# A change to a kernel

A Trainium2 kernel in raw Bass. Each change is traced through the code before it is run; then its result is given, and at the end why.

## The inputs

From the reference program:

~~~python
D_MODEL = 1024
BATCH = 1
SEQ = 1024
DEPTH = 1
DEC_BATCH = 8
DEC_SEQ = 4
PAST_LEN = 8192
PAGE_SIZE = 128
D_MIX = D_MODEL
D_POOL = D_MIX // 2
POOL_WINDOWS = (2, 4, 8, 16)
POOL_GROUP = D_POOL // len(POOL_WINDOWS)
POOL_STATE = max(POOL_WINDOWS) - 1
D_CONV = D_MIX - D_POOL
CONV_WIDTH = 31
CONV_STATE = CONV_WIDTH - 1
D_IN = D_POOL + 2 * D_CONV
D_PLE = 256
N_KEYS = 128
N_EXPERTS = N_KEYS * N_KEYS
PEER_HEADS = 8
PEER_TOPK = 16
D_KEY = 256
D_HALF = D_KEY // 2
TOK_BLOCK = 128
EPS = 1e-6
kernel_name = 'hymba_pool_conformer_peer_decoder_step'
_drawn_inputs = setup_inputs
def setup_inputs(seed: int = 0) -> dict:
    key = jax.random.key(seed)
    ks = jax.random.split(key, 32)
    nrm = lambda k, shape, s: jax.random.normal(k, shape, jnp.float32) * s
    gain = lambda k, shape: 1.0 + 0.05 * jax.random.normal(k, shape, jnp.float32)
    return {
        'x_prompt': nrm(ks[0], (BATCH, SEQ, D_MODEL), 1.0),
        'x_sample': nrm(ks[1], (DEC_BATCH, DEC_SEQ, D_MODEL), 1.0),
        'state_pool': nrm(ks[2], (DEPTH, DEC_BATCH, POOL_STATE, D_POOL), 1.0),
        'state_conv': nrm(ks[3], (DEPTH, DEC_BATCH, CONV_STATE, D_CONV), 0.5),
        'p_prompt': nrm(ks[4], (DEPTH, BATCH, SEQ, D_PLE), 1.0),
        'p_sample': nrm(ks[5], (DEPTH, DEC_BATCH, DEC_SEQ, D_PLE), 1.0),
        'g_mix': gain(ks[6], (DEPTH, D_MODEL)),
        'w_in': nrm(ks[7], (DEPTH, D_MODEL, D_IN), D_MODEL ** -0.5),
        'w_pool': nrm(ks[8], (DEPTH, len(POOL_WINDOWS), POOL_GROUP, POOL_GROUP), POOL_GROUP ** -0.5),
        'pool_scale': gain(ks[9], (DEPTH, D_POOL)),
        'w_dw': nrm(ks[10], (DEPTH, CONV_WIDTH, D_CONV), CONV_WIDTH ** -0.5),
        'b_dw': nrm(ks[11], (DEPTH, D_CONV), 0.02),
        'ln_g': gain(ks[12], (DEPTH, D_CONV)),
        'ln_b': nrm(ks[13], (DEPTH, D_CONV), 0.02),
        'w_out': nrm(ks[14], (DEPTH, D_MIX, D_MODEL), D_MIX ** -0.5),
        'g_ffn': gain(ks[15], (DEPTH, D_MODEL)),
        'w_q': nrm(ks[16], (DEPTH, D_MODEL, PEER_HEADS * D_KEY), D_MODEL ** -0.5),
        'sub_keys': nrm(ks[17], (DEPTH, PEER_HEADS, 2, N_KEYS, D_HALF), D_HALF ** -0.5),
        'u_tab': nrm(ks[18], (DEPTH, N_EXPERTS, D_MODEL), D_MODEL ** -0.5),
        'v_tab': nrm(ks[19], (DEPTH, N_EXPERTS, D_MODEL), 0.5),
        'g_ple': gain(ks[20], (DEPTH, D_MODEL)),
        'w_ple_gate': nrm(ks[21], (DEPTH, D_MODEL, D_MODEL), D_MODEL ** -0.5),
        'w_ple_proj': nrm(ks[22], (DEPTH, D_PLE, D_MODEL), D_PLE ** -0.5),
        'g_final': gain(ks[23], (D_MODEL,)),
    }
def setup_inputs(seed=0):
    import zlib
    import numpy as np
    out = dict(_drawn_inputs(seed))
    spreads = {}
    factors = {'ln_b': 3.036, 'g_ple': 7.688}
    for name, (base, spread) in spreads.items():
        noise = np.random.default_rng([zlib.crc32(name.encode()), seed]).standard_normal(out[name].shape)
        drawn = base * np.exp(spread * noise) if base else spread * noise
        out[name] = __import__('jax').numpy.asarray(drawn.astype(out[name].dtype))
    for name, factor in factors.items():
        out[name] = (out[name] * factor).astype(out[name].dtype)
    return out
~~~

## The kernel

This version passes the check below. Parts that the changes do not touch are left out, as marked.

~~~python
from contextlib import ExitStack
import concourse.bass as bass
from concourse import mybir
ALU = mybir.AluOpType
ACT = mybir.ActivationFunctionType
AX_X = mybir.AxisListType.X
F32 = mybir.dt.float32
F32R = mybir.dt.float32r
U32 = mybir.dt.uint32
P = 128
D = 1024
DC = D // P
SEQ = 1024
DEC_B, DEC_S = 8, 4
TS = DEC_B * DEC_S
T = SEQ + TS
NTH = 3
TH = T // NTH
NT = SEQ // P + 1
LAST = SEQ - 2 * TH
D_HALF_MIX = 512
MC = D_HALF_MIX // P
# ... lines 23 to 27 left out
HEADS = 8
TOPK = 16
NKEYS = 128
EPS = 1e-6
NEG = -3.0e38
GROUP = 4
SUPER = 4
BLOCK_T = 32
VEC = {"g_mix": 0, "g_ffn": 8, "g_ple": 16, "g_final": 24, "pool_scale": 32, "b_dw": 36, "ln_g": 40, "ln_b": 44}
NVEC = 48
class Chain:
    def __init__(self, eng, sem):
        self.eng, self.sem, self.n = eng, sem, 0
    def restart(self):
        self.eng.sem_clear(self.sem)
        self.n = 0
    def step(self, ins):
        self.n += 1
        ins.then_inc(self.sem, 1)
        self.eng.wait_ge(self.sem, self.n)
ENDED = []
class Phase:
    def __init__(self, nc, name):
        self.nc, self.name, self.ctx = nc, name, ExitStack()
# ... lines 52 to 56 left out
    def sb(self, name, shape, dt=F32):
        return self.ctx.enter_context(self.nc.sbuf_tensor(f"{self.name}_{name}", shape, dt))
    def ps(self, name, shape):
        return self.ctx.enter_context(self.nc.psum_tensor(f"{self.name}_{name}", shape, F32))
    def sem(self, name):
        s = self.ctx.enter_context(self.nc.semaphore(f"{self.name}_{name}"))
        ENDED.append(s)
        return s
    def sems(self, name, n):
        return [self.sem(f"{name}{i}") for i in range(n)]
    def block(self):
        return self.ctx.enter_context(self.nc.Block())
def start_free(eng, sems):
    for s in sems:
        eng.sem_inc(s, 1)
def thirds(ap):
    return ap.rearrange("p (a b) -> p a b", a=NTH)
def flat(ap):
    return ap.rearrange("p a b -> p (a b)")
def flat4(ap):
    return ap.rearrange("p a b c -> p (a b) c")
def load_inputs(nc, io, M):
    with Phase(nc, "ld") as ph:
# ... lines 80 to 95 left out
        sq_used, order = ph.sems("sq_used", 2), ph.sem("order")
        block = ph.block()
        xp = io["x_prompt"][0].rearrange("(n p) d -> n p d", p=P)
        @block.sync
        def _(sp):
            with sp.Fori(0, SEQ // P // 2) as n:
                for b in range(2):
                    sp.wait_ge(x_out[b], n + 1)
                    sp.dma_start(xin[b][:, :], xp[bass.ds(2 * n + b, 1), :, :].rearrange("a p d -> p (a d)")).then_inc(x_in[b], 16)
            sp.dma_start(xlast[:, :], io["x_sample"].rearrange("b s d -> (b s) d")).then_inc(xlast_in, 16)
# ... lines 106 to 168 left out
        def _(dve):
# ... lines 170 to 186 left out
            nc.vector.tensor_copy(flat(M.pool_pre[:, :, :]), small[1][:, 0:480]).then_inc(small_out, 1)
# ... lines 188 to 192 left out
            nc.vector.tensor_copy(M.taps[:, :, TAPS:TAPS + 1], M.vec[:, VEC["b_dw"]:VEC["b_dw"] + MC].rearrange(
                "p (c k) -> p c k", k=1))
class SquareSum:
    def __init__(self, nc, ph, M, buffers):
        self.nc, self.M, self.buffers = nc, M, buffers
# ... lines 198 to 203 stand in the diff
        act.nop()
        self.nc.scalar.activation(self.buffers[b][:, :].rearrange("p (o t) -> p o t", o=1), self.M.hT[:, bass.ds(i, 1), :],
                                  ACT.Square).then_inc(self.squared, 1)
    def add(self, dve, i, b):
        dve.wait_ge(self.squared, i + 1)
# ... lines 209 to 218 stand in the diff
        summed, rooted, inverted = ph.sem("summed"), ph.sem("rooted"), ph.sem("inverted")
        scaled, rounded, split, pool_split = ph.sem("scaled"), ph.sem("rounded"), ph.sem("split"), ph.sem("pool_split")
        spilled = ph.sem("spilled")
# ... lines 222 to 227 stand in the diff
        @block.scalar
        def _(act):
            for th in range(NTH):
                act.wait_ge(summed, th + 1)
                nc.scalar.activation(std[:, th * TH:(th + 1) * TH], mean[:, th, 0:TH], ACT.Sqrt,
                                     bias=M.eps[:, 0:1]).then_inc(rooted, 1)
            for c in range(DC):
                act.wait_ge(scaled, c + 1)
                nc.scalar.copy(hi[:, c, :], x[c % NB][:, :]).then_inc(rounded, 1)
        @block.tensor
        def _(pe):
            for th in range(NTH):
                nc.tensor.matmul(mean[:, th, 0:TH], M.mean_d[:, :], M.total[:, th * TH:(th + 1) * TH],
                                 start=True, stop=True).then_inc(summed, 1)
        @block.gpsimd
        def _(pool):
            for c in on_pool:
# ... lines 245 to 250 stand in the diff
                dve.wait_ge(rooted, th + 1)
                nc.vector.reciprocal(rstd[:, th * TH:(th + 1) * TH], std[:, th * TH:(th + 1) * TH]).then_inc(inverted, 1)
            dve.wait_ge(inverted, NTH)
            def free(c):
                if c in on_pool:
                    dve.wait_ge(pool_split, sum(k <= c for k in on_pool))
                else:
                    dve.wait_ge(split, sum(k not in on_pool for k in range(c + 1)))
            def subtract(c):
                if c not in on_pool:
                    dve.wait_ge(rounded, c + 1)
# ... lines 262 to 272 left out
def three_pass(nc, out, w_hi, w_lo, x_hi, x_lo, th, first=True, final=True):
    cols = slice(th * TH, (th + 1) * TH)
    for c in range(DC):
        nc.tensor.matmul(out, w_hi[:, c, :], x_hi[:, c, cols], start=(first and c == 0), stop=False)
        nc.tensor.matmul(out, w_hi[:, c, :], x_lo[:, c, cols], start=False, stop=False)
        last = nc.tensor.matmul(out, w_lo[:, c, :], x_hi[:, c, cols], start=False, stop=(final and c == DC - 1))
    return last
def mixer(nc, io, M):
    with Phase(nc, "mx") as ph:
        raw = [ph.sb(f"raw{k}", [P, DC, P]) for k in range(2)]
# ... lines 283 to 297 left out
        w_split = ph.sems("w_split", 2)
        w_used = ph.sems("w_used", 2)
        sigmoid, gated, conved, moved = ph.sem("sigmoid"), ph.sem("gated"), ph.sem("conved"), ph.sem("moved")
        saved = ph.sem("saved")
        third_done, third_out = ph.sem("third_done"), ph.sem("third_out")
        order, order_s = ph.sem("order"), ph.sem("order_s")
# ... lines 304 to 306 left out
        block = ph.block()
# ... lines 308 to 387 left out
        def _(dve):
# ... lines 389 to 391 left out
            with dve.Fori(0, MC) as c:
# ... lines 393 to 409 left out
                for k in range(TAPS):
                    src, src_s = ufull[:, k:k + SEQ], ufull_s[:, :, k:k + DEC_S]
# ... lines 412 to 426 left out
            for g, w in enumerate(WINDOWS):
# ... lines 428 to 442 left out
                at = n - SEQ
                chain.step(nc.vector.tensor_tensor(count[:, 0:16], cur[:, at:at + 16], count[:, 0:16], ALU.mult))
                nc.vector.tensor_tensor(M.mix[:, g, 0:16], count[:, 0:16], pfull[:, g, POOL_PRE:POOL_PRE + 16], ALU.subtract)
                nc.vector.scalar_tensor_tensor(out=M.mix[:, g, 16:SEQ], in0=cur[:, at + 16:at + SEQ], scalar=1.0 / w,
                                               in1=pfull[:, g, POOL_PRE + 16:POOL_PRE + SEQ], op0=ALU.mult, op1=ALU.subtract)
                at = n_s - DEC_S
                chain.step(nc.vector.scalar_tensor_tensor(
                    out=M.mix[:, g, SEQ:T].rearrange("p (b s) -> p b s", b=DEC_B), in0=cur_s[:, :, at:n_s], scalar=1.0 / w,
                    in1=pfull_s[:, g, :, POOL_PRE:POOL_PRE + DEC_S], op0=ALU.mult, op1=ALU.subtract))
# ... lines 452 to 462 stand in the diff
        ya = ph.ps("ya", [P, NTH, 512])
        rows = ph.ps("rows", [P, 2, 512])
        wp_in, rows_turned, rows_copied, rows_out = ph.sem("wp_in"), ph.sem("rows_turned"), ph.sem("rows_copied"), ph.sem("rows_out")
# ... lines 466 to 473 stand in the diff
                (M.ulast, 0, CONV_PRE, crow, 0), (M.ulast, CONV_PRE, n_conv, crow, 1),
                (M.ulast, CONV_PRE + n_conv, n_conv, crow, 2)]
        cs = io["conv_state_sample"][0].rearrange("b s c -> (b s) c")
        dests = [io["pool_state_prompt"][0, 0], io["pool_state_sample"][0].rearrange("b s c -> (b s) c"),
                 io["conv_state_prompt"][0, 0], cs[0:n_conv, :], cs[n_conv:2 * n_conv, :]]
# ... lines 479 to 502 stand in the diff
                for th in range(NTH):
# ... lines 504 to 608 stand in the diff
                for b in range(2):
                    act.wait_ge(added[b], n + 2)
                    squares.square(act, 2 * n + b, b)
        @block.tensor
        def _(pe):
            start_free(pe, added)
            with pe.Fori(0, ws.pairs) as n:
                for b in range(2):
                    pe.wait_ge(added[b], n + 1)
                    ws.product(pe, n, b, out[b], M.x_hi, M.x_lo)
        @block.vector
        def _(dve):
            with dve.Fori(0, ws.pairs) as n:
                for b in range(2):
                    dve.wait_ge(ws.used[b], n + 2)
                    row = M.hT[:, bass.ds(2 * n + b, 1), :].rearrange("p o (a b) -> p (o a) b", a=NTH)
                    nc.vector.tensor_tensor(row, row, out[b][:, :, 0:TH], ALU.add).then_inc(added[b], 1)
                    squares.add(dve, 2 * n + b, b)
class Ranking:
    def __init__(self, nc, ph, M):
        self.nc, self.M = nc, M
        self.key_s, self.key_at = ph.sb("key_s", [P, 2, TOPK]), ph.sb("key_at", [P, 2, TOPK])
        self.cand, self.rest = ph.sb("cand", [P, TOPK, TOPK]), ph.sb("rest", [P, TOPK * TOPK])
        self.top, self.top_at = ph.sb("top", [P, TOPK]), ph.sb("top_at", [P, TOPK], U32)
        self.rank = ph.sb("rank", [P, 2, TOPK], U32)
        self.same = ph.sb("same", [P, 2, TOPK, TOPK])
        self.best, self.idx = ph.sb("best", [P, HEADS, TOPK]), ph.sb("idx", [P, 2, HEADS, TOPK])
# ... lines 636 to 664 left out
        ws = WeightStream(nc, ph, io["w_q"][0], 2 * HEADS)
# ... lines 666 to 676 left out
        q_out, third_done = ph.sem("q_out"), ph.sem("third_done")
# ... lines 678 to 680 left out
        order = ph.sem("order")
        cleared = ph.sem("cleared")
        block = ph.block()
        @block.sync
        def _(sp):
            sp.dma_start(keys[:, :, :], io["sub_keys"][0].rearrange("h s k c -> k (h s) c")).then_inc(keys_in, 16)
            ws.start(sp)
            with sp.Fori(0, ws.pairs) as n:
                for b in range(2):
                    ws.load(sp, n, b)
        @block.gpsimd
        def _(pool):
            for b in range(2):
                nc.gpsimd.memset(score[b][:, NT - 1, :], 0.0).then_inc(cleared, 1)
            with pool.Fori(0, ws.pairs) as n:
                for b in range(2):
                    ws.halve(pool, n, b)
# ... lines 698 to 777 left out
N_TILES = SEQ // P
BLOCKS = T // BLOCK_T
def hidden_and_weights(nc, io, M):
    with Phase(nc, "hw") as ph:
        raw = [ph.sb(f"raw{b}", [P, D]) for b in range(2)]
        u_hi = [ph.sb(f"uhi{b}", [P, DC, P], F32R) for b in range(2)]
        u_lo = [ph.sb(f"ulo{b}", [P, DC, P], F32R) for b in range(2)]
        hid = [ph.sb(f"hid{b}", [P, T]) for b in range(2)]
# ... lines 786 to 794 left out
        hid_ps = ph.ps("hid", [P, NTH, 512])
# ... lines 796 to 800 left out
        third_done, third_out = ph.sem("third_done"), ph.sem("third_out")
        hid_stored, hid_free = ph.sems("hid_stored", 2), ph.sems("hid_free", 2)
        one_made = ph.sems("one_made", SLOTS)
        w_done, hi_out, w_out, w_stored = ph.sems("w_done", 2), ph.sems("hi_out", 2), ph.sems("w_out", 2), ph.sems("w_stored", 2)
        shifted, exped, probed, picks_turned = ph.sem("shifted"), ph.sem("exped"), ph.sem("probed"), ph.sem("picks_turned")
        order = ph.sem("order")
        block = ph.block()
# ... lines 808 to 812 left out
        def _(sp):
            start_free(sp, (u_turned, u_turned))
            with sp.Fori(0, NKEYS // 2) as n:
                for b in range(2):
                    sp.wait_ge(u_turned, 2 * n + b + 1)
                    sp.dma_start(raw[b][:, :], u_rows[bass.ds(2 * n + b, 1), :, :].rearrange("a p d -> p (a d)")).then_inc(u_in[b], 16)
            sp.wait_ge(u_turned, NKEYS + 1)
            sp.dma_start(raw[0][:, :], u_rows[0]).then_inc(u_in[0], 16)
# ... lines 821 to 921 left out
        def _(dve):
# ... lines 923 to 942 left out
            def one_hots(k, n):
                cur, t0 = curs[k % 2], k * 2 * GROUP
                chain.step(nc.vector.tensor_copy(cur[:, :, :], picks[:, :, t0:t0 + 2 * GROUP]))
                for g in range(GROUPS_A_CHUNK):
# ... lines 947 to 949 left out
                    for t in range(GROUP):
                        at = g * GROUP + t
# ... lines 952 to 991 left out
def combine(nc, io, M):
    with Phase(nc, "cb") as ph:
        raw = [ph.sb(f"raw{b}", [P, D]) for b in range(2)]
        v_hi = [ph.sb(f"vhi{b}", [P, SUPER, D], F32R) for b in range(2)]
        v_lo = [ph.sb(f"vlo{b}", [P, SUPER, D], F32R) for b in range(2)]
        c_hi = [ph.sb(f"chi{b}", [P, SUPER, T], F32R) for b in range(2)]
        c_lo = [ph.sb(f"clo{b}", [P, SUPER, T], F32R) for b in range(2)]
# ... lines 999 to 1005 stand in the diff
        squared, summed = ph.sem("squared"), ph.sem("summed")
        block = ph.block()
        v_rows = io["v_tab"][0].rearrange("(n p) d -> n p d", p=P)
        SUMS = DC * NTH
        supers = NKEYS // SUPER
        @block.sync
        def _(sp):
            start_free(sp, (v_split, v_split, c_split, c_split))
            with sp.Fori(0, supers // 2) as m:
                for b in range(2):
                    def load_third(th):
                        x = NTH * b + th
                        sp.wait_ge(c_split, 2 * NTH * m + x + 1)
                        sp.dma_start(wt[x % 2][:, :], M.weights[bass.ds(2 * m + b, 1), :, th * TH * SUPER:(th + 1) * TH * SUPER]
                                     .rearrange("a j t -> j (a t)")).then_inc(c_in[x % 2], 16)
                        sp.dma_start(hid[x % 2][:, :, :], M.hidden[bass.ds(2 * SUPER * m + SUPER * b, SUPER), :, th * TH:(th + 1) * TH]
                                     .rearrange("i j t -> j i t")).then_inc(c_in[x % 2], 16)
                    def load_v(i):
                        sp.wait_ge(v_split, 2 * SUPER * m + SUPER * b + i + 1)
                        sp.dma_start(raw[i % 2][:, :], v_rows[bass.ds(2 * SUPER * m + SUPER * b + i, 1), :, :]
                                     .rearrange("a p d -> p (a d)")).then_inc(v_in[i % 2], 16)
                    load_third(0)
                    load_v(0)
                    load_v(1)
                    load_third(1)
# ... lines 1031 to 1059 stand in the diff
                if c >= 2:
                    act.wait_ge(summed, c - 1)
                nc.scalar.activation(flat(hid[c % 2][:, 0:NTH, :]), M.hT[:, c, :], ACT.Square).then_inc(squared, 1)
        @block.tensor
        def _(pe):
            pe.sem_inc(bank_done, SUMS + 1)
            pe.sem_inc(added, 8)
# ... lines 1067 to 1075 stand in the diff
                        for i in range(SUPER):
                            nc.tensor.matmul(out, v_hi[b][:, i, ws], c_hi[b][:, i, cols], start=(i == 0), stop=False)
                            nc.tensor.matmul(out, v_hi[b][:, i, ws], c_lo[b][:, i, cols], start=False, stop=False)
                            last = nc.tensor.matmul(out, v_lo[b][:, i, ws], c_hi[b][:, i, cols], start=False, stop=(i == SUPER - 1))
                        last.then_inc(bank_done, 1)
        @block.vector
        def _(dve):
            def make(m, x):
                dve.wait_ge(c_in[x % 2], 32 * (NTH * m + x // 2 + 1))
                nc.vector.tensor_tensor(hid[x % 2][:, :, :], hid[x % 2][:, :, :],
                                        wt[x % 2][:, :].rearrange("p (t i) -> p i t", i=SUPER), ALU.mult).then_inc(c_made, 1)
            def split(m, x):
                b, th = divmod(x, NTH)
                dve.wait_ge(c_round, 2 * NTH * m + x + 1)
                nc.vector.tensor_tensor(c_lo[b][:, :, th * TH:(th + 1) * TH], hid[x % 2][:, :, :],
                                        c_hi[b][:, :, th * TH:(th + 1) * TH].bitcast(F32), ALU.subtract).then_inc(c_split, 1)
# ... lines 1092 to 1097 stand in the diff
                for r in range(SUMS):
                    th, odd = divmod(r, 6)
                    if th < NTH and odd == 0:
                        make(ahead, NTH * (1 - b) + th)
# ... lines 1102 to 1111 stand in the diff
            step(supers // 2 - 1, 0, supers // 2 - 1)
            def sum_squares(c):
                dve.wait_ge(squared, c + 1)
                sq = flat(hid[c % 2][:, 0:NTH, :])
                if c == 0:
                    nc.vector.tensor_copy(M.total[:, :], sq).then_inc(summed, 1)
                else:
                    dve.wait_ge(summed, c)
                    nc.vector.tensor_tensor(M.total[:, :], M.total[:, :], sq, ALU.add).then_inc(summed, 1)
            for r in range(SUMS):
                add(supers // 2 - 1, 1, r)
# ... lines 1123 to 1131 stand in the diff
        wp = [ph.sb(f"wp{b}", [P, KP, P]) for b in range(2)]
        sig = [ph.sb(f"sig{b}", [P, T]) for b in range(2)]
# ... lines 1134 to 1136 left out
        wp_in, proj_done, sigmoid, gated, added = ph.sems("wp_in", 2), ph.sem("proj_done"), ph.sem("sigmoid"), ph.sem("gated"), ph.sem("added")
        squares = SquareSum(nc, ph, M, sig)
        block = ph.block()
        wp_cols = io["w_ple_proj"][0].rearrange("(c p) e -> p c e", p=P)
        @block.sync
# ... lines 1142 to 1160 stand in the diff
            for r in range(NT):
                if r >= 2:
                    pe.wait_ge(p_out, r - 1)
                rows = P if r < N_TILES else TS
# ... lines 1165 to 1182 left out
        def _(act):
            for r in range(NT):
                act.wait_ge(p_turned, r + 1)
                rows = P if r < N_TILES else TS
# ... lines 1187 to 1206 left out
def normalise_and_store(nc, io, M):
    with Phase(nc, "st") as ph:
        y = [ph.sb(f"y{b}", [P, D]) for b in range(2)]
        g_row = ph.sb("g_row", [P, D])
        std, rstd = ph.sb("std", [P, NT]), ph.sb("rstd", [P, NT])
        turn = [ph.ps(f"turn{b}", [P, DC, P]) for b in range(2)]
        mean = ph.ps("mean", [P, NT])
        g_in, summed, rooted, inverted = ph.sem("g_in"), ph.sem("summed"), ph.sem("rooted"), ph.sem("inverted")
        turned, scaled, stored = ph.sem("turned"), ph.sem("scaled"), ph.sems("stored", 2)
        block = ph.block()
# ... lines 1217 to 1232 left out
        def _(act):
            act.dma_start(g_row[:, :], io["g_final"].partition_broadcast(P)).then_inc(g_in, 16)
            act.wait_ge(summed, 1)
            for rows, tiles in parts:
                nc.scalar.activation(std[0:rows, tiles], mean[0:rows, tiles], ACT.Sqrt, bias=M.eps[0:rows, 0:1]).then_inc(rooted, 1)
# ... lines 1238 to 1253 left out
        def _(sp):
            for t in range(NT):
                sp.wait_ge(scaled, t + 1)
                if t < N_TILES:
                    sp.dma_start(io["y_prompt"][0, t * P:(t + 1) * P, :], y[t % 2][:, :]).then_inc(stored[t % 2], 16)
                else:
                    sp.dma_start(io["y_sample"].rearrange("b s d -> (b s) d"), y[t % 2][0:TS, :]).then_inc(stored[t % 2], 16)
            sp.wait_ge(stored[0], 16 * ((NT + 1) // 2))
            sp.wait_ge(stored[1], 16 * (NT // 2))
# ... lines 1263 to 1266 left out
        def _(sp):
            for s in ended[0::3]:
                sp.sem_clear(s)
        @block.scalar
        def _(act):
            for s in ended[1::3]:
                act.sem_clear(s)
        @block.vector
        def _(dve):
            for s in ended[2::3]:
                dve.sem_clear(s)
# ... lines 1278 to 1280 left out
def decoder_step(nc, io):
    ENDED.clear()
    with Phase(nc, "m") as ph:
        M = Memory()
        M.hidden = nc.dram_tensor("hidden", (NKEYS, P, T), F32).ap()
        M.weights = nc.dram_tensor("weights", (NKEYS // SUPER, P, T * SUPER), F32).ap()
        M.h_spill = nc.dram_tensor("h_spill", (DC, P, T), F32).ap()
        M.ident, M.iota = ph.sb("ident", [P, P]), ph.sb("iota", [P, P])
        M.mean_d, M.mean_c = ph.sb("mean_d", [P, P]), ph.sb("mean_c", [P, P])
        M.vec = ph.sb("vec", [P, NVEC])
        M.eps = ph.sb("eps", [P, 1])
        M.pool_passed, M.dve_passed = ph.sem("pool_passed"), ph.sem("dve_passed")
        with Phase(nc, "m1") as p1:
            M.x_hi, M.x_lo = p1.sb("x_hi", [P, DC, T], F32R), p1.sb("x_lo", [P, DC, T], F32R)
            with Phase(nc, "m2") as p2:
                M.hT = p2.sb("hT", [P, DC, T])
                M.mix = p2.sb("mix", [P, DC, T])
# ... lines 1298 to 1302 left out
                with Phase(nc, "t1") as pt:
                    M.total = pt.sb("total", [P, T])
# ... lines 1305 to 1314 stand in the diff
                M.ranking = Ranking(nc, p3, M)
                key_scores(nc, io, M)
                hidden_and_weights(nc, io, M)
        with Phase(nc, "m4") as p4:
            M.hT, M.total = p4.sb("hT", [P, DC, T]), p4.sb("total", [P, T])
            clear_ended(nc, (M.pool_passed, M.dve_passed))
# ... lines 1321 to 1328 stand in the diff
         ("pool_state_sample", (1, DEC_B, POOL_PRE, D_HALF_MIX)), ("conv_state_sample", (1, DEC_B, CONV_PRE, D_HALF_MIX))]
_INS = ["x_prompt", "x_sample", "state_pool", "state_conv", "p_prompt", "p_sample", "g_mix", "w_in", "w_pool", "pool_scale",
        "w_dw", "b_dw", "ln_g", "ln_b", "w_out", "g_ffn", "w_q", "sub_keys", "u_tab", "v_tab", "g_ple", "w_ple_gate",
        "w_ple_proj", "g_final"]
def kernel(**inputs):
# ... lines 1334 to 1338 left out
    arrays, io = {}, {}
    for name in _INS:
        a = _np.ascontiguousarray(inputs[name])
        arrays[f"in_{name}_dram"] = a
        io[name] = nc.dram_tensor(f"in_{name}_dram", a.shape, _mybir.dt.from_np(a.dtype), kind="ExternalInput").ap()
    for name, shape in _OUTS:
        io[name] = nc.dram_tensor(f"out_{name}_dram", shape, _mybir.dt.float32, kind="ExternalOutput").ap()
# ... lines 1346 to 1348 left out
~~~

## The check

Each version is built for the chip and then run in the instruction-level simulator with its race detector on. The run must end, and the outputs must be finite and agree with the reference within bounds. A version can fail by a data race, a semaphore race, a deadlock, NaN or inf, wrong values, a read of memory that it has not written, or a refusal by the build. The simulator fills memory that was never written with NaN and refuses most reads of bytes that still belong to an earlier tile.

## Change 1, to the kernel above

~~~diff
--- before.py
+++ after.py
@@ -198,6 +198,7 @@
         self.squared, self.summed = ph.sem("sq_squared"), ph.sem("sq_summed")
     def start(self, pool):
         self.nc.gpsimd.memset(self.M.total[:, :], 0.0).then_inc(self.summed, 1)
+        pool.wait_ge(self.summed, 1)
         pool.sem_inc(self.summed, 1)
     def square(self, act, i, b):
         act.wait_ge(self.summed, i + 1)
@@ -209,10 +210,55 @@
         dve.wait_ge(self.summed, i + 2)
         self.nc.vector.tensor_tensor(self.M.total[:, :], self.M.total[:, :], self.buffers[b][:, :],
                                      ALU.add).then_inc(self.summed, 1)
-def normalise(nc, M, name, gain, hi, lo, spill=None):
+class WeightStream:
+    def __init__(self, nc, ph, w, chunks):
+        self.nc, self.pairs = nc, chunks // 2
+        self.cols = w.rearrange("(c p) e -> p c e", p=P)
+        self.raw = [ph.sb(f"raw{b}", [P, DC, P]) for b in range(2)]
+        self.hi = [ph.sb(f"whi{b}", [P, DC, P], F32R) for b in range(2)]
+        self.lo = [ph.sb(f"wlo{b}", [P, DC, P], F32R) for b in range(2)]
+        self.loaded = ph.sems("w_loaded", 2)
+        self.rounded = ph.sems("w_rounded", 2)
+        self.split = ph.sems("w_split", 2)
+        self.used = ph.sems("w_used", 2)
+        self.passed = ph.sem("w_passed")
+    def start(self, sp):
+        start_free(sp, self.split + self.used)
+    def load(self, sp, n, b):
+        sp.wait_ge(self.split[b], n + 1)
+        sp.dma_start(self.raw[b][:, :, :], self.cols[:, :, bass.ds(n * 2 * P + b * P, P)]).then_inc(self.loaded[b], 16)
+    def load_first(self, sp):
+        self.start(sp)
+        for b in range(2):
+            self.load(sp, 0, b)
+    def load_rest(self, sp):
+        with sp.Fori(1, self.pairs) as n:
+            for b in range(2):
+                self.load(sp, n, b)
+    def halve_rest(self, pool):
+        self.halve(pool, 0, 1)
+        with pool.Fori(1, self.pairs) as n:
+            for b in range(2):
+                self.halve(pool, n, b)
+    def halve(self, pool, n, b):
+        pool.wait_ge(self.loaded[b], 16 * n + 16)
+        pool.wait_ge(self.used[b], n + 1)
+        pool.sem_inc(self.passed, 1)
+        self.nc.gpsimd.tensor_copy(self.hi[b][:, :, :], self.raw[b][:, :, :]).then_inc(self.rounded[b], 1)
+        pool.wait_ge(self.rounded[b], n + 1)
+        self.nc.gpsimd.tensor_tensor(flat(self.lo[b][:, :, :]), flat(self.raw[b][:, :, :]),
+                                     flat(self.hi[b][:, :, :]).bitcast(F32), ALU.subtract).then_inc(self.split[b], 1)
+    def product(self, pe, n, b, out, x_hi, x_lo, third_done=None):
+        pe.wait_ge(self.split[b], n + 2)
+        for th in range(NTH):
+            last = three_pass(self.nc, out[:, th, 0:TH], self.hi[b], self.lo[b], x_hi, x_lo, th)
+            if third_done is not None and th < NTH - 1:
+                last.then_inc(third_done, 1)
+        last.then_inc(self.used[b], 1)
+def normalise(nc, M, name, gain, hi, lo, spill=None, ahead=None):
     with Phase(nc, name) as ph:
         NB = 4
-        on_pool = (0, 3, 5)
+        on_pool = (0, 3, 5) if ahead is None else (0, 3)
         x = [ph.sb(f"x{b}", [P, T]) for b in range(NB)]
         std, rstd = ph.sb("std", [P, T]), ph.sb("rstd", [P, T])
         mean = ph.ps("mean", [P, NTH, 512])
@@ -222,6 +268,8 @@
         block = ph.block()
         @block.sync
         def _(sp):
+            if ahead is not None:
+                ahead.load_first(sp)
             if spill is not None:
                 sp.dma_start(spill.rearrange("c p t -> p c t"), M.hT[:, :, :]).then_inc(spilled, 16)
                 sp.wait_ge(spilled, 16)
@@ -245,6 +293,8 @@
                 pool.wait_ge(rounded, c + 1)
                 nc.gpsimd.tensor_tensor(lo[:, c, :], x[c % NB][:, :], hi[:, c, :].bitcast(F32),
                                         ALU.subtract).then_inc(pool_split, 1)
+            if ahead is not None:
+                ahead.halve(pool, 0, 0)
         @block.vector
         def _(dve):
             for th in range(NTH):
@@ -452,11 +502,11 @@
                 nc.vector.tensor_copy(M.plast[:, g, 0:POOL_PRE], pfull[:, g, SEQ:SEQ + POOL_PRE])
                 chain.step(nc.vector.tensor_copy(M.plast[:, g, POOL_PRE:POOL_PRE * 9].rearrange("p (b s) -> p b s", b=DEC_B),
                                                  pfull_s[:, g, :, DEC_S:DEC_S + POOL_PRE]))
-def mixer_tail(nc, io, M):
+def mixer_tail(nc, io, M, ahead):
     with Phase(nc, "mt") as ph:
         wp = ph.sb("wp", [P, MC, P])
         sq = [ph.sb(f"sq{b}", [P, T]) for b in range(2)]
-        inv, rstd = ph.sb("inv", [P, T]), ph.sb("rstd", [P, T])
+        std, rstd = ph.sb("std", [P, T]), ph.sb("rstd", [P, T])
         prow = ph.sb("prow", [P, 2, D_HALF_MIX])
         crow = ph.sb("crow", [P, 3, D_HALF_MIX])
         mean = ph.ps("mean", [P, NTH, 512])
@@ -466,8 +516,7 @@
         ya_done, ya_out = ph.sem("ya_done"), ph.sem("ya_out")
         meaned, centred, squared, summed = ph.sem("meaned"), ph.sem("centred"), ph.sem("squared"), ph.sem("summed")
         inverted, rooted, normed, rounded = ph.sem("inverted"), ph.sem("rooted"), ph.sem("normed"), ph.sem("rounded")
-        swished, pscaled = ph.sem("swished"), ph.sem("pscaled")
-        order = ph.sem("order")
+        swished = ph.sem("swished")
         block = ph.block()
         n_pool, n_conv = DEC_B * POOL_PRE, DEC_B * CONV_PRE // 2
         jobs = [(M.plast, 0, POOL_PRE, prow, 0), (M.plast, POOL_PRE, n_pool, prow, 1),
@@ -479,24 +528,31 @@
         @block.sync
         def _(sp):
             sp.dma_start(wp[:, :, :], io["w_pool"][0].rearrange("g c d -> c g d")).then_inc(wp_in, 16)
+            ahead.load_first(sp)
             for j, (_, _, n, row, r) in enumerate(jobs):
                 sp.wait_ge(rows_copied, j + 1)
                 sp.dma_start(dests[j], row[0:n, r, :]).then_inc(rows_out, 16)
             sp.wait_ge(rows_out, 16 * len(jobs))
+        @block.gpsimd
+        def _(pool):
+            ahead.halve(pool, 0, 0)
+            for g in range(MC):
+                pool.wait_ge(rounded, g + 1)
+                nc.gpsimd.tensor_tensor(M.x_lo[:, g, :], M.mix[:, g, :], M.x_hi[:, g, :].bitcast(F32), ALU.subtract)
         @block.tensor
         def _(pe):
+            def pooled_map(g):
+                for th in range(NTH):
+                    last = nc.tensor.matmul(ya[:, th, 0:TH], wp[:, g, :], M.mix[:, g, th * TH:(th + 1) * TH],
+                                            start=True, stop=True)
+                last.then_inc(ya_done, 1)
             for c in range(MC):
                 for th in range(NTH):
                     last = nc.tensor.matmul(mean[:, th, 0:TH], M.mean_c[:, :], M.mix[:, MC + c, th * TH:(th + 1) * TH],
                                             start=(c == 0), stop=(c == MC - 1))
             last.then_inc(meaned, 1)
-            for j, (src, at, n, _, _) in enumerate(jobs):
-                if j >= 2:
-                    pe.wait_ge(rows_copied, j - 1)
-                for c in range(MC):
-                    last = nc.tensor.transpose(rows[0:n, j % 2, c * P:(c + 1) * P], src[:, c, at:at + n], M.ident[:, :])
-                last.then_inc(rows_turned, 1)
             pe.wait_ge(wp_in, 16)
+            pooled_map(0)
             pe.wait_ge(centred, MC)
             for c in range(MC):
                 pe.wait_ge(squared, c + 1)
@@ -504,105 +560,71 @@
                     last = nc.tensor.matmul(mean[:, th, 0:TH], M.mean_c[:, :], sq[c % 2][:, th * TH:(th + 1) * TH],
                                             start=(c == 0), stop=(c == MC - 1))
                 last.then_inc(summed, 1)
-            for g in range(MC):
-                if g:
-                    pe.wait_ge(ya_out, g)
-                for th in range(NTH):
-                    last = nc.tensor.matmul(ya[:, th, 0:TH], wp[:, g, :], M.mix[:, g, th * TH:(th + 1) * TH],
-                                            start=True, stop=True)
-                last.then_inc(ya_done, 1)
+            for g in range(1, MC):
+                pe.wait_ge(ya_out, g)
+                pooled_map(g)
+            for j, (src, at, n, _, _) in enumerate(jobs):
+                if j >= 2:
+                    pe.wait_ge(rows_copied, j - 1)
+                for c in range(MC):
+                    last = nc.tensor.transpose(rows[0:n, j % 2, c * P:(c + 1) * P], src[:, c, at:at + n], M.ident[:, :])
+                last.then_inc(rows_turned, 1)
         @block.scalar
         def _(act):
+            def scale_group(g):
+                act.wait_ge(ya_done, g + 1)
+                nc.scalar.activation(thirds(M.mix[:, g, :]), ya[:, :, 0:TH], ACT.Copy,
+                                     scale=M.vec[:, VEC["pool_scale"] + g:VEC["pool_scale"] + g + 1]).then_inc(ya_out, 1)
+            scale_group(0)
             for c in range(MC):
                 act.wait_ge(centred, c + 1)
                 if c >= 2:
                     act.wait_ge(summed, c - 1)
                 nc.scalar.activation(sq[c % 2][:, :], M.mix[:, MC + c, :], ACT.Square).then_inc(squared, 1)
-            act.wait_ge(inverted, 1)
-            nc.scalar.activation(rstd[:, :], inv[:, :], ACT.Sqrt).then_inc(rooted, 1)
+            act.wait_ge(summed, MC)
+            nc.scalar.activation(thirds(std[:, :]), mean[:, :, 0:TH], ACT.Sqrt, bias=M.eps[:, 0:1]).then_inc(rooted, 1)
             for g in range(MC):
-                act.wait_ge(ya_done, g + 1)
-                nc.scalar.activation(thirds(M.mix[:, g, :]), ya[:, :, 0:TH], ACT.Copy,
-                                     scale=M.vec[:, VEC["pool_scale"] + g:VEC["pool_scale"] + g + 1]).then_inc(ya_out, 1)
+                if g:
+                    scale_group(g)
+                act.wait_ge(ya_out, g + 1)
+                nc.scalar.copy(M.x_hi[:, g, :], M.mix[:, g, :]).then_inc(rounded, 1)
             for c in range(MC):
                 act.wait_ge(normed, c + 1)
                 nc.scalar.activation(M.mix[:, MC + c, :], M.mix[:, MC + c, :], ACT.Silu,
                                      scale=M.vec[:, VEC["ln_g"] + c:VEC["ln_g"] + c + 1],
                                      bias=M.vec[:, VEC["ln_b"] + c:VEC["ln_b"] + c + 1]).then_inc(swished, 1)
-            act.wait_ge(swished, MC)
-            act.wait_ge(ya_out, MC)
-            for c in range(DC):
-                nc.scalar.copy(M.x_hi[:, c, :], M.mix[:, c, :]).then_inc(rounded, 1)
+                act.wait_ge(swished, c + 1)
+                nc.scalar.copy(M.x_hi[:, MC + c, :], M.mix[:, MC + c, :]).then_inc(rounded, 1)
         @block.vector
         def _(dve):
-            chain = Chain(dve, order)
             dve.wait_ge(meaned, 1)
             for c in range(MC):
                 nc.vector.tensor_tensor(thirds(M.mix[:, MC + c, :]), thirds(M.mix[:, MC + c, :]), mean[:, :, 0:TH],
                                         ALU.subtract).then_inc(centred, 1)
+            dve.wait_ge(rooted, 1)
+            nc.vector.reciprocal(rstd[:, :], std[:, :]).then_inc(inverted, 1)
+            dve.wait_ge(inverted, 1)
+            for c in range(MC):
+                nc.vector.tensor_tensor(M.mix[:, MC + c, :], M.mix[:, MC + c, :], rstd[:, :], ALU.mult).then_inc(normed, 1)
             for j, (_, _, n, row, r) in enumerate(jobs):
                 dve.wait_ge(rows_turned, j + 1)
                 nc.vector.tensor_copy(row[0:n, r, :], rows[0:n, j % 2, :]).then_inc(rows_copied, 1)
-            dve.wait_ge(summed, MC)
-            chain.step(nc.vector.tensor_scalar(thirds(inv[:, :]), mean[:, :, 0:TH], EPS, None, ALU.add))
-            nc.vector.reciprocal(inv[:, :], inv[:, :]).then_inc(inverted, 1)
-            dve.wait_ge(rooted, 1)
-            for c in range(MC):
-                nc.vector.tensor_tensor(M.mix[:, MC + c, :], M.mix[:, MC + c, :], rstd[:, :], ALU.mult).then_inc(normed, 1)
-            for c in range(DC):
+            for c in range(MC, DC):
                 dve.wait_ge(rounded, c + 1)
                 nc.vector.tensor_tensor(M.x_lo[:, c, :], M.mix[:, c, :], M.x_hi[:, c, :].bitcast(F32), ALU.subtract)
-class WeightStream:
-    def __init__(self, nc, ph, w, chunks):
-        self.nc, self.pairs = nc, chunks // 2
-        self.cols = w.rearrange("(c p) e -> p c e", p=P)
-        self.raw = [ph.sb(f"raw{b}", [P, DC, P]) for b in range(2)]
-        self.hi = [ph.sb(f"whi{b}", [P, DC, P], F32R) for b in range(2)]
-        self.lo = [ph.sb(f"wlo{b}", [P, DC, P], F32R) for b in range(2)]
-        self.loaded = ph.sems("w_loaded", 2)
-        self.rounded = ph.sems("w_rounded", 2)
-        self.split = ph.sems("w_split", 2)
-        self.used = ph.sems("w_used", 2)
-        self.passed = ph.sem("w_passed")
-    def start(self, sp):
-        start_free(sp, self.split + self.used)
-    def load(self, sp, n, b):
-        sp.wait_ge(self.split[b], n + 1)
-        sp.dma_start(self.raw[b][:, :, :], self.cols[:, :, bass.ds(n * 2 * P + b * P, P)]).then_inc(self.loaded[b], 16)
-    def halve(self, pool, n, b):
-        pool.wait_ge(self.loaded[b], 16 * n + 16)
-        pool.wait_ge(self.used[b], n + 1)
-        pool.sem_inc(self.passed, 1)
-        self.nc.gpsimd.tensor_copy(self.hi[b][:, :, :], self.raw[b][:, :, :]).then_inc(self.rounded[b], 1)
-        pool.wait_ge(self.rounded[b], n + 1)
-        self.nc.gpsimd.tensor_tensor(flat(self.lo[b][:, :, :]), flat(self.raw[b][:, :, :]),
-                                     flat(self.hi[b][:, :, :]).bitcast(F32), ALU.subtract).then_inc(self.split[b], 1)
-    def product(self, pe, n, b, out, x_hi, x_lo, third_done=None):
-        pe.wait_ge(self.split[b], n + 2)
-        for th in range(NTH):
-            last = three_pass(self.nc, out[:, th, 0:TH], self.hi[b], self.lo[b], x_hi, x_lo, th)
-            if third_done is not None and th < NTH - 1:
-                last.then_inc(third_done, 1)
-        last.then_inc(self.used[b], 1)
-def out_projection(nc, io, M):
+def out_projection(nc, M, ws):
     with Phase(nc, "op") as ph:
-        ws = WeightStream(nc, ph, io["w_out"][0], DC)
         out = [ph.ps(f"out{b}", [P, NTH, 512]) for b in range(2)]
         added = ph.sems("added", 2)
         squares = SquareSum(nc, ph, M, [ph.sb(f"sq{b}", [P, T]) for b in range(2)])
         block = ph.block()
         @block.sync
         def _(sp):
-            ws.start(sp)
-            with sp.Fori(0, ws.pairs) as n:
-                for b in range(2):
-                    ws.load(sp, n, b)
+            ws.load_rest(sp)
         @block.gpsimd
         def _(pool):
             squares.start(pool)
-            with pool.Fori(0, ws.pairs) as n:
-                for b in range(2):
-                    ws.halve(pool, n, b)
+            ws.halve_rest(pool)
         @block.scalar
         def _(act):
             with act.Fori(0, ws.pairs) as n:
@@ -999,7 +1021,7 @@
         wt = [ph.sb(f"wt{b}", [P, TH * SUPER]) for b in range(2)]
         hid = [ph.sb(f"hid{b}", [P, SUPER, TH]) for b in range(2)]
         bank = ph.ps("bank", [P, 8, 512])
-        h_in = ph.sem("h_in")
+        h_in = ph.sems("h_in", DC)
         v_in, v_round, v_split = ph.sems("v_in", 2), ph.sem("v_round"), ph.sem("v_split")
         c_in, c_made, c_round, c_split = ph.sems("c_in", 2), ph.sem("c_made"), ph.sem("c_round"), ph.sem("c_split")
         bank_done, added = ph.sem("bank_done"), ph.sem("added")
@@ -1031,29 +1053,46 @@
                     load_v(2)
                     load_third(2)
                     load_v(3)
+        first = ("third", 0), ("v", 0), ("v", 1), ("third", 1), ("v", 2), ("third", 2), ("v", 3)
         @block.gpsimd
         def _(pool):
-            with pool.Fori(0, supers // 2) as m:
-                for b in range(2):
-                    pool.wait_ge(bank_done, 2 * SUMS * m + SUMS * b + 1)
-                    for i in range(SUPER):
-                        pool.wait_ge(v_in[i % 2], 16 * (SUPER * m + SUPER // 2 * b + i // 2 + 1))
-                        pool.sem_inc(M.pool_passed, 1)
-                        nc.gpsimd.tensor_copy(v_hi[b][:, i, :], raw[i % 2][:, :]).then_inc(v_round, 1)
-                        pool.wait_ge(v_round, 2 * SUPER * m + SUPER * b + i + 1)
-                        nc.gpsimd.tensor_tensor(v_lo[b][:, i, :], raw[i % 2][:, :], v_hi[b][:, i, :].bitcast(F32),
-                                                ALU.subtract).then_inc(v_split, 1)
+            def split_v(m, b):
+                pool.wait_ge(bank_done, 2 * SUMS * m + SUMS * b + 1)
+                for i in range(SUPER):
+                    pool.wait_ge(v_in[i % 2], 16 * (SUPER * m + SUPER // 2 * b + i // 2 + 1))
+                    pool.sem_inc(M.pool_passed, 1)
+                    nc.gpsimd.tensor_copy(v_hi[b][:, i, :], raw[i % 2][:, :]).then_inc(v_round, 1)
+                    pool.wait_ge(v_round, 2 * SUPER * m + SUPER * b + i + 1)
+                    nc.gpsimd.tensor_tensor(v_lo[b][:, i, :], raw[i % 2][:, :], v_hi[b][:, i, :].bitcast(F32),
+                                            ALU.subtract).then_inc(v_split, 1)
+            pool.wait_ge(v_split, SUPER + 2)
+            with pool.Fori(0, supers // 2 - 1) as m:
+                split_v(m, 1)
+                split_v(m + 1, 0)
+            split_v(supers // 2 - 1, 1)
         @block.scalar
         def _(act):
-            act.wait_ge(c_in[1], 32)
-            act.dma_start(M.hT[:, :, :], M.h_spill.rearrange("c p t -> p c t")).then_inc(h_in, 16)
-            with act.Fori(0, supers // 2) as m:
-                for b in range(2):
-                    act.wait_ge(bank_done, 2 * SUMS * m + SUMS * b + 1)
-                    for th in range(NTH):
-                        x = NTH * b + th
-                        act.wait_ge(c_made, 2 * NTH * m + x + 1)
-                        nc.scalar.copy(c_hi[b][:, :, th * TH:(th + 1) * TH], hid[x % 2][:, :, :]).then_inc(c_round, 1)
+            def round_third(m, b, th):
+                x = NTH * b + th
+                act.wait_ge(c_made, 2 * NTH * m + x + 1)
+                nc.scalar.copy(c_hi[b][:, :, th * TH:(th + 1) * TH], hid[x % 2][:, :, :]).then_inc(c_round, 1)
+            def round_coefficients(m, b):
+                act.wait_ge(bank_done, 2 * SUMS * m + SUMS * b + 1)
+                for th in range(NTH):
+                    round_third(m, b, th)
+            for kind, i in first:
+                if kind == "third":
+                    round_third(0, 0, i)
+                else:
+                    act.wait_ge(v_in[i % 2], 16 * (i // 2 + 1))
+                    nc.scalar.copy(v_hi[0][:, i, :], raw[i % 2][:, :]).then_inc(v_round, 1)
+                if i == 2 and kind == "v":
+                    for c in range(DC):
+                        act.dma_start(M.hT[:, c, :], M.h_spill[c]).then_inc(h_in[c], 16)
+            with act.Fori(0, supers // 2 - 1) as m:
+                round_coefficients(m, 1)
+                round_coefficients(m + 1, 0)
+            round_coefficients(supers // 2 - 1, 1)
             act.wait_ge(c_split, NTH * supers + 2)
             for c in range(DC):
                 act.wait_ge(added, SUMS * (supers - 1) + NTH * (c + 1) + 8)
@@ -1067,9 +1106,10 @@
             with pe.Fori(0, supers // 2) as m:
                 for b in range(2):
                     pe.wait_ge(v_split, 2 * SUPER * m + SUPER * (b + 1) + 2)
-                    pe.wait_ge(c_split, 2 * NTH * m + NTH * (b + 1) + 2)
                     for r in range(SUMS):
                         mm, th = divmod(r, NTH)
+                        if mm == 0:
+                            pe.wait_ge(c_split, 2 * NTH * m + NTH * b + th + 1 + 2)
                         pe.wait_ge(added, 2 * SUMS * m + SUMS * b + r + 1)
                         ws, cols = slice(mm * P, (mm + 1) * P), slice(th * TH, (th + 1) * TH)
                         out = bank[:, r % 8, 0:TH]
@@ -1092,6 +1132,8 @@
             def add(m, b, r):
                 mm, th = divmod(r, NTH)
                 dve.wait_ge(bank_done, 2 * SUMS * m + SUMS * b + r + 1 + SUMS + 1)
+                if b == 0 and th == 0:
+                    dve.wait_ge(h_in[mm], 16)
                 h = M.hT[:, mm, th * TH:(th + 1) * TH]
                 nc.vector.tensor_tensor(h, h, bank[:, r % 8, 0:TH], ALU.add).then_inc(added, 1)
             def step(m, b, ahead):
@@ -1102,10 +1144,14 @@
                     if th < NTH and odd == 4:
                         split(ahead, NTH * (1 - b) + th)
                     add(m, b, r)
-            for x in range(NTH):
-                make(0, x)
-                split(0, x)
-            dve.wait_ge(h_in, 16)
+            for kind, i in first:
+                if kind == "third":
+                    make(0, i)
+                    split(0, i)
+                else:
+                    dve.wait_ge(v_round, i + 1)
+                    nc.vector.tensor_tensor(v_lo[0][:, i, :], raw[i % 2][:, :], v_hi[0][:, i, :].bitcast(F32),
+                                            ALU.subtract).then_inc(v_split, 1)
             with dve.Fori(0, supers // 2 - 1) as m:
                 step(m, 0, m)
                 step(m, 1, m + 1)
@@ -1123,9 +1169,8 @@
                 if r % NTH == NTH - 1 and r > NTH:
                     sum_squares(r // NTH - 1)
             sum_squares(DC - 1)
-def layer_input_gate(nc, io, M):
+def layer_input_gate(nc, io, M, ws):
     with Phase(nc, "pg") as ph:
-        ws = WeightStream(nc, ph, io["w_ple_gate"][0], DC)
         KP = D_PLE // P
         p_rows = ph.sb("p_rows", [P, NT, D_PLE])
         pT = ph.sb("pT", [P, KP, T])
@@ -1142,19 +1187,20 @@
         def _(sp):
             sp.dma_start(p_rows[:, 0:N_TILES, :], io["p_prompt"][0, 0].rearrange("(n p) e -> p n e", p=P)).then_inc(p_in, 16)
             sp.dma_start(p_rows[0:TS, N_TILES, :], io["p_sample"][0].rearrange("b s e -> (b s) e")).then_inc(p_in, 16)
-            ws.start(sp)
             start_free(sp, (proj_done, proj_done))
-            with sp.Fori(0, ws.pairs) as n:
+            def load_projection(n, b):
+                sp.wait_ge(proj_done, 2 * n + b + 1)
+                sp.dma_start(wp[b][:, :, :], wp_cols[:, :, bass.ds(2 * P * n + P * b, P)]).then_inc(wp_in[b], 16)
+            for b in range(2):
+                load_projection(0, b)
+            with sp.Fori(1, ws.pairs) as n:
                 for b in range(2):
                     ws.load(sp, n, b)
-                    sp.wait_ge(proj_done, 2 * n + b + 1)
-                    sp.dma_start(wp[b][:, :, :], wp_cols[:, :, bass.ds(2 * P * n + P * b, P)]).then_inc(wp_in[b], 16)
+                    load_projection(n, b)
         @block.gpsimd
         def _(pool):
             squares.start(pool)
-            with pool.Fori(0, ws.pairs) as n:
-                for b in range(2):
-                    ws.halve(pool, n, b)
+            ws.halve_rest(pool)
         @block.tensor
         def _(pe):
             pe.wait_ge(p_in, 32)
@@ -1305,10 +1351,11 @@
                     load_inputs(nc, io, M)
                     normalise(nc, M, "n1", VEC["g_mix"], M.x_hi, M.x_lo)
                 mixer(nc, io, M)
-                mixer_tail(nc, io, M)
                 with Phase(nc, "t2") as pt:
                     M.total = pt.sb("total", [P, T])
-                    out_projection(nc, io, M)
+                    ws = WeightStream(nc, pt, io["w_out"][0], DC)
+                    mixer_tail(nc, io, M, ws)
+                    out_projection(nc, M, ws)
                     normalise(nc, M, "n2", VEC["g_ffn"], M.x_hi, M.x_lo, spill=M.h_spill)
             with Phase(nc, "m3") as p3:
                 M.sv, M.si = p3.sb("sv", [P, NT, 2 * HEADS, TOPK]), p3.sb("si", [P, NT, 2 * HEADS, TOPK])
@@ -1321,8 +1368,9 @@
             combine(nc, io, M)
             with Phase(nc, "m5") as p5:
                 M.x_hi, M.x_lo = p5.sb("x_hi", [P, DC, T], F32R), p5.sb("x_lo", [P, DC, T], F32R)
-                normalise(nc, M, "n3", VEC["g_ple"], M.x_hi, M.x_lo)
-                layer_input_gate(nc, io, M)
+                ws = WeightStream(nc, p5, io["w_ple_gate"][0], DC)
+                normalise(nc, M, "n3", VEC["g_ple"], M.x_hi, M.x_lo, ahead=ws)
+                layer_input_gate(nc, io, M, ws)
             normalise_and_store(nc, io, M)
 _OUTS = [("y_prompt", (1, SEQ, D)), ("y_sample", (DEC_B, DEC_S, D)),
          ("pool_state_prompt", (1, 1, POOL_PRE, D_HALF_MIX)), ("conv_state_prompt", (1, 1, CONV_PRE, D_HALF_MIX)),
~~~

### Trace

1. The diff, hunk by hunk.
 - `SquareSum.start`: gpsimd waits `summed` >= 1 between the memset and its own `sem_inc`.
 - `WeightStream` moves above `normalise` and gains `load_first`, `load_rest` and `halve_rest`.
 - `normalise` takes `ahead`. With it, `on_pool` is (0, 3), sync calls `load_first`, and gpsimd ends with `halve(pool, 0, 0)`.
 - `mixer_tail`: `inv` becomes `std`, Sqrt comes before reciprocal, `order` and `pscaled` are dropped, a gpsimd program is added, and PE, ACT and DVE orders change.
 - `out_projection` receives `ws` and uses `load_rest` and `halve_rest`.
 - `combine`: `h_in` becomes 8 semaphores. The first super's v split moves to ACT and DVE. Pool and ACT loops are rotated, and PE's `c_split` wait is split by third.
 - `layer_input_gate` receives `ws`; its loads start at n=1.
 - `decoder_step`: `ws` is allocated in `t2` and in `m5`.

2. `SquareSum`. The memset gives `summed` = 1, the wait passes, and `sem_inc` gives 2. The first DVE add waits for `i + 2` = 2, so nothing else increments before that. `square` 0 waits for 1 and only writes its own buffer; `square` 2 waits for 3, which is add 0. The new wait makes 1 imply that the memset has landed.

3. `WeightStream` counts, pairs = 4. `start_free` sets `split[b]` = `used[b]` = 1. `load(0,b)` waits `split[b]` >= 1 and posts 16. `halve(0,0)` waits `loaded[0]` >= 16 and `used[0]` >= 1, then makes `split[0]` = 2. In the next block, `halve_rest` does (0,1), then n = 1..3, both b. Each (n,b) is halved exactly once. `load(1,0)` waits `split[0]` >= 2, so raw[0] has been consumed. `product(0,b)` waits `split[b]` >= 2 and gives `used[b]` = 2; `halve(1,b)` waits `used[b]` >= 2. Last trip n=3: `loaded` 64, `used` 4, `split` 5 for the product. Can the raw[1] DMA crossing the block boundary be read early? No: `halve(0,1)` waits `loaded[1]` >= 16, and the buffer stays allocated in the outer phase.

4. `normalise` with `ahead`. Chunk 5 moves from pool to DVE. `free(c)` counts both semaphores from `on_pool` itself, and `subtract` tests membership, so the counts follow. The driving loop in lines 262 to 272 is left out. The added pool halve touches only `ws` buffers.

5. `mixer_tail`, PE and ACT. PE: mean sums, `meaned`; `pooled_map(0)` gives `ya_done` = 1; then `centred` >= 4. ACT: `scale_group(0)` waits `ya_done` >= 1, giving `ya_out` = 1; then the squares. Is there a cycle? PE reaches `pooled_map(0)` without needing ACT, and DVE centring needs only `meaned`. Squares: c=2 waits `summed` >= 1, c=3 waits 2, and PE feeds these from `squared`. No cycle.
 `mean` is overwritten by PE only after `centred` >= 4, when DVE has finished reading. ACT reads it for `std` after `summed` >= 4, and PE never writes it again. For g=1, PE waits `ya_out` >= 1 before rewriting `ya`; ACT waits `ya_done` >= 2; `ya_out` becomes 2. The last is g=3 with `ya_out` = 4. `ya` has one reader and strict handoff.

6. `mixer_tail`, DVE. It waits `rooted` >= 1, which follows `summed` 4, hence `squared` 4 and `centred` 4. The in-place multiply on `M.mix` therefore follows every square read. `reciprocal` reads `std`, and `inverted` >= 1 is awaited before `rstd` is used, which covers the same-engine read after write that the Trainium skill, on VectorE, says needs a semaphore. sqrt(var + eps) then reciprocal equals the old value.
 Jobs: PE transposes after the maps, j=2 waits `rows_copied` >= 1, j=4 waits 3. DVE waits `rows_turned` j+1. The two slots of `rows` are separate banks. PSUM use is 3 + 3 + 2 = 8 banks, unchanged.

7. `mixer_tail`, halves. ACT's pooled copies post `rounded` 1..4, each after `ya_out` >= g+1. The conv ones wait `swished` >= c+1 and post 5..8. Pool waits g+1 for g = 0..3; DVE waits 5..8 for c = 4..7. Together all eight `x_lo` chunks are written once. Are pool operands legal? `M.mix`, `M.x_hi` and `M.x_lo` are all SBUF, so the PSUM ban does not bite. Pool's subtractions carry no increment, so their completion rests on the block's end. The old DVE subtractions into `x_lo` also ended bare, but that is a different engine; the exit code of `Block` is not printed. The next block's PE reads `x_lo` only after `split[0]` and block entry. This stays a small open risk.

8. Space at `mixer_tail`, bytes per partition: `x_hi`/`x_lo`/`hT`/`mix` 4 × 33792 = 135168; constants about 2244; `total` 4224; `ws` 6 × 4096 = 24576; tail 2048 + 8448 + 8448 + 4096 + 6144 = 29184. That is 195396. `plast` and `ulast` by their indices are at least 4 × 135 × 4 + 4 × 270 × 4 = 6480, giving 201876 of about 212,800. Lines 1298 to 1302 may add the pre-state and taps: 480 and perhaps 960 words plus about 512 bytes, near 208150. That would leave under 5 KiB, and the total cannot be fully formed because those lines are left out. `m5` during n3 is about 2244 + 38016 + 67584 + 24576 + 25344, far below.

9. `combine`, first super. SP's order is third 0, v0, v1, third 1, v2, third 2, v3, the same as `first`. ACT: `c_made` 1, then `v_in[0]` 16, `v_in[1]` 16, `c_made` 2, `v_in[0]` 32. `load_v(2)` needs `v_split` >= 3, given by DVE's v0 subtraction, which needs `v_round` 1. DVE reaches it after `split(0,0)`, needing `c_round` 1. The chain advances. Third 2 needs `c_split` >= 3, from split 0; v3 needs `v_split` >= 4, from v1. Closed without a cycle.

10. `combine`, handover to pool. Pool waits `v_split` >= 6, meaning 2 free plus 4 by DVE, which implies `v_round` = 4. `split_v(0,1)`: `bank_done` >= 25, which PE's initial increment gives; `v_in[0]` >= 48; own round makes 5 and the wait is 4 + 0 + 1 = 5. No two engines increment `v_round` or `v_split` concurrently. `split_v(1,0)` waits `bank_done` >= 49 = 25 + 24, so super 0's reads are over. The loop covers m = 0..14 and the tail does (15,1): 31 supers plus the first is 32. ACT's rotated loop covers the same set.

11. PE's `c_split` wait: th=0 at m=0, b=0 needs 3, the first third; th=2 needs 5, the old value. For b=1: 6, 7, 8. Chunks with mm > 0 come after all three. Rewrites of `c_hi[b]` still wait on `bank_done`.

12. `h_in`. Eight ACT DMAs each post 16 to their own semaphore. DVE's `add` at b=0, th=0 waits `h_in[mm]` before touching chunk mm, and b=1 follows. The first `add` on each chunk, m=0, is guarded. `h_spill` was written and awaited through `spilled` in an earlier block.

13. `layer_input_gate`. `proj_done` starts at 2, so `load_projection(0,0)` and (0,1) pass. At n=1, `ws.load(1,0)` needs `split[0]` >= 2 (already met in n3), and `ws.load(1,1)` needs `halve(0,1)`, whose load is already issued. `load_projection(1,0)` needs 3, which PE provides from the wp loads issued first. No cycle appears.

14. Weighing. No certain fault was found. The riskiest new access is pool taking over `v_hi`, `v_lo` and `v_round` after ACT and DVE, closed by `pool.wait_ge(v_split, SUPER + 2)`. Remaining doubts are the SBUF total with unseen lines and pool's unsignalled `x_lo` writes across the block end. The forecast is a pass.

Verdict before the run: it passes the check (chance of passing: 83 in 100).

### Result

The version passed the check.

## Why change 1 passed

A near version failed with a semaphore race:

~~~text
SemaphoreRace: Pool (I-6607) increments semaphore 240:cb_v_round from 4 to 5 and is not ordered after DVE (I-7592)'s wait for it >= 4, which can be met by Activation (I-6732) (incremented it to 4) and also by this update: on hardware the wait may pass after either.
~~~

From that version to this one:

~~~diff
--- before.py
+++ after.py
@@ -1066,4 +1066,5 @@
                     nc.gpsimd.tensor_tensor(v_lo[b][:, i, :], raw[i % 2][:, :], v_hi[b][:, i, :].bitcast(F32),
                                             ALU.subtract).then_inc(v_split, 1)
+            pool.wait_ge(v_split, SUPER + 2)
             with pool.Fori(0, supers // 2 - 1) as m:
                 split_v(m, 1)
~~~

The tightest place is the handover of `v_round` in `combine`. For the first super, ACT raises it with `nc.scalar.copy(v_hi[0][:, i, :], ...)`, 1 to 4, and DVE waits `dve.wait_ge(v_round, i + 1)`, the last being >= 4. Pool then continues the same semaphore in `split_v(0, 1)`, from 4 to 5.

`pool.wait_ge(v_split, SUPER + 2)` orders the two. `v_split` starts at 2 from `start_free`, and each DVE subtraction adds one only after its own `v_round` wait. So 6 means that DVE has passed the wait for 4.

The near version is this one without that line. Pool's other waits do not supply the order: `bank_done` >= 25 is met by PE's initial `pe.sem_inc(bank_done, SUMS + 1)`. The `v_in[0]` wait for 48 needs the load of the next super's first row, which waits only for `v_split` >= 5, reached after DVE's third subtraction. DVE's wait for 4 may still be pending, and so may ACT's increment to 4, which that wait counts. The message names exactly this: Pool's 4 to 5 against DVE's wait >= 4, which ACT's increment can also meet.

The deciding rule is that an increment must be ordered after a wait it could also meet, or after the increments that the wait counted; the message names the wait.

The trace in hindsight. The forecast was right. Step 10 decided it: `v_split` >= 6 places Pool after all four DVE subtractions, hence after DVE's last `v_round` wait. It argued from increments ("No two engines increment"), while the checker's pair is an increment against a wait; either order is enough, and the same line gives both.

Step 8 rested on left-out lines for its total, and step 4 on the unseen driving loop. Step 7 left Pool's unsignalled `x_lo` subtractions open across the block end. The pass settles for the simulator that the build found space and that this crossing raised no race; it settles nothing about the chip.

To carry over. When a first trip's increments of a shared semaphore move to another engine, check that the engine continuing the count is ordered after every waiter on the earlier values, or after the increments that those waits counted.
